# A change to a kernel

A Trainium2 kernel in raw Bass. Each change is traced through the code before it is run; then its result is given, and at the end why.

## The inputs

From the reference program:

~~~python
D_MODEL = 1024
BATCH = 1
SEQ = 512
DEPTH = 2
D_CONV = D_MODEL
CONV_WIDTH = 3
RET_HEADS = 4
RET_QK_DIM = 128
RET_V_DIM = 256
RET_QK = RET_HEADS * RET_QK_DIM
RET_V = RET_HEADS * RET_V_DIM
CHUNK = 128
ROPE_BASE = 10000.0
D_FF = 4 * D_MODEL
EPS = 1e-6
MAX_START = 1024
IN_SIZES = (D_CONV, D_CONV, D_CONV, RET_QK, RET_QK, RET_V, RET_V, D_MODEL, D_MODEL)
D_IN = 3 * D_CONV + 2 * RET_QK + 2 * RET_V + 2 * D_MODEL
DEPTH_2 = 1
GRID_W = 64
CTX_LEN = 256
N_MIXERS = 2
N_MOD = 6
NORM_EPS = 1e-6
NA_HEADS = 16
NA_HEAD_DIM = D_MODEL // NA_HEADS
NA_WIN_H = 8
NA_WIN_W = 16
HY_FILTER_WIDTH = 64
HY_EMB_DIM = 33
HY_BANDS = (HY_EMB_DIM - 1) // 2
HY_SHORT_WIDTH = 3
HY_DECAY_TARGET = 1e-2
HY_SHORT_DECAY_PCT = 0.3
HY_LONG_DECAY_PCT = 1.5
D_FF_2 = 2816
FFN_CONV_WIDTH = 3
_drawn_inputs = setup_inputs
def setup_inputs(seed=0):
    out = dict(first_inputs(seed))
    for name, value in second_inputs(seed + 1).items():
        if name != "x":
            out[name + "_2"] = value
    return out
def setup_inputs(seed=0):
    import zlib
    import numpy as np
    out = dict(_drawn_inputs(seed))
    spreads = {}
    factors = {'ret_norm': 6.576,
     'norm_final': 2.727,
     'l0_norm1_2': 7.842,
     'l0_na_q_gain_2': 8.0,
     'l0_na_k_gain_2': 8.0,
     'l0_na_rpb_2': 8.0,
     'l0_ffn_conv_b_2': 31.567,
     'l0_norm2_2': 8.0}
    for name, (base, spread) in spreads.items():
        noise = np.random.default_rng([zlib.crc32(name.encode()), seed]).standard_normal(out[name].shape)
        drawn = base * np.exp(spread * noise) if base else spread * noise
        out[name] = __import__('jax').numpy.asarray(drawn.astype(out[name].dtype))
    for name, factor in factors.items():
        out[name] = (out[name] * factor).astype(out[name].dtype)
    return out
~~~

## The kernel

This version passes the check below. Parts that the changes do not touch are left out, as marked.

~~~python
from contextlib import ExitStack
import numpy as np
import concourse.bass as bass
from concourse import mybir
F32 = mybir.dt.float32
F32R = mybir.dt.float32r
I32 = mybir.dt.int32
ACT = mybir.ActivationFunctionType
ALU = mybir.AluOpType
AX_X = mybir.AxisListType.X
P = 128
D = 1024
DT = D // P
S = 512
# ... lines 15 to 18 left out
RH, RQK, RV = 4, 128, 256
TOK = S // P
# ... lines 21 to 54 left out
MOD_TILES = 6 * DT
MOD_LAYER = MOD_TILES // DEPTH
MOD_GROUP = MOD_LAYER // FF_GROUPS
MOD_CTX = 2 * DT * MOD_GROUP // MOD_TILES
MOD_REST = MOD_GROUP - MOD_CTX
MOD_GROUPS = MOD_TILES // MOD_GROUP
MOD_ORDER = [t for g in range(MOD_GROUPS) for t in
             [g * MOD_CTX + s for s in range(MOD_CTX)] + [2 * DT + g * MOD_REST + s for s in range(MOD_REST)]]
CTX = 256
GRID_W, GRID_H = 64, S // 64
NH, HD = 16, 64
WIN = 16
CT = CTX // P
# ... lines 68 to 93 stand in the diff
MASKED = 1e30
BIG = 3e38
FF2 = 2816
FF2_T = FF2 // P
FF2_GROUPS = [8, 8, 6]
ATT_JOB = DEPTH * LAYER_JOBS
# ... lines 100 to 114 left out
PAR_KG = PAR_QG + 1
# ... lines 116 to 118 left out
PAR_BCTX = PAR_BMOD + 2 * MOD_TILES
PAR_FREQ = PAR_BCTX + 4 * DT
PAR_COND = PAR_FREQ + 1
PARAMS = -(-(PAR_COND + 2 * DT) // 8) * 8
HALF_PI = float(np.pi / 2)
PI_LOW = 3.1415925
INV_2PI = float(1.0 / (2.0 * np.pi))
TWO_PI_1 = 6.28125
TWO_PI_2 = 1.9350051879882812e-03
TWO_PI_3 = float(2 * np.pi - 6.28125 - 1.9350051879882812e-03)
ROUND_MAGIC = 12582912.0
def build(nc, x, ctx_in, weights, mod_weights, params, positions, decay, key_mask, rpb, block_ones, ident, out):
# ... lines 131 to 133 left out
    with ctx:
        sem = lambda name: ctx.enter_context(nc.semaphore(name))
        KB = 1024
        base = -(-nc.sbuf_base // 64) * 64
        def at(name, offset, shape, dt=F32):
            return nc.alloc_sbuf_tensor_at(name, [P, *shape], dt, offset=base + offset)
# ... lines 140 to 142 left out
        X = at("X", 0, [DT, S])
# ... lines 144 to 152 left out
        par = at("par", 204 * KB, [PARAMS])
        ones = at("ones", 204 * KB + 4 * PARAMS, [P])
        mod = at("mod", 204 * KB + 4 * PARAMS + 512, [2 * MOD_TILES])
        cond = at("cond", 204 * KB + 4 * PARAMS + 512 + 8 * MOD_TILES, [DT, 2])
        eps = at("eps", 204 * KB + 4 * PARAMS + 512 + 8 * MOD_TILES + 64, [1])
        small = at("small", 204 * KB + 4 * PARAMS + 512 + 8 * MOD_TILES + 96, [8])
        mod_ctx = at("mod_ctx", 204 * KB + 4 * PARAMS + 512 + 8 * MOD_TILES + 320, [4 * DT])
        E = at("E", 104 * KB, [4, S])
        ROOT, SUMSQ = 2, 3
# ... lines 162 to 165 left out
        V_hi = at("V_hi", 80 * KB, [TOK, RH * RV], F32R)
        V_lo = at("V_lo", 96 * KB, [TOK, RH * RV], F32R)
        z_pos = at("z_pos", 124 * KB, [S], I32)
        z = at("z", 48 * KB, [2, S + 4])
        HC_hi = at("HC_hi", 80 * KB, [DT, CTX], F32R)
        HC_lo = at("HC_lo", 88 * KB, [DT, CTX], F32R)
        HC_lo_f = at("HC_lo_f", 88 * KB, [DT, CTX])
        ctx_sb = at("ctx_sb", 96 * KB, [DT, CTX])
# ... lines 174 to 203 stand in the diff
        w_hi_ready = sem("w_hi_ready")
        w_lo_ready = sem("w_lo_ready")
        jobs_done = sem("jobs_done")
        bank_free = sem("bank_free")
        tiles_ready = sem("tiles_ready")
        v_banks = sem("v_banks")
# ... lines 210 to 239 left out
        item_ready = sem("item_ready")
        v_mm = sem("v_mm")
        v_ready = sem("v_ready")
        bias_ready = sem("bias_ready")
        s_ready = sem("s_ready")
        min_ready = sem("min_ready")
# ... lines 246 to 252 stand in the diff
        conv_ready = sem("conv_ready")
        out_stored = sem("out_stored")
        block = ctx.enter_context(nc.Block())
        @block.sync
        def _(sp):
            sp.dma_start(X[:, :, :], x).then_inc(in_loaded, 16)
# ... lines 259 to 269 left out
        def _(pool):
            def low(n, q):
                pool.wait_ge(w_hi_ready, n + 1)
                nc.gpsimd.tensor_tensor(w_lo[:, q, :], w_raw[:, q, :], w_hi[:, q, :].bitcast(F32),
                                        ALU.subtract).then_inc(w_lo_ready, 1)
            def low_rounds(first, last):
                with pool.Fori(first, last) as i:
# ... lines 277 to 280 left out
            with pool.Fori(0, QUARTERS // 2) as b:
                for half in range(2):
                    for s in range(QT_JOBS):
                        low(b * (2 * QT_JOBS) + (ATT_JOB + half * QT_JOBS + s), (half * QT_JOBS + s) % RING)
                    for hh in range(QT_HEADS):
                        head = b * (2 * QT_HEADS) + (half * QT_HEADS + hh)
                        side = hh % 2
# ... lines 288 to 295 stand in the diff
                                toeplitz[:, side, t:t + n], ALU.subtract)
                        last.then_inc(bias_ready, 1)
            low_rounds(WO_ROUND, ROUNDS)
        @block.tensor
        def _(pe):
            def product(dst, w, xs, start, stop):
                for a, (l, r) in enumerate(((0, 0), (0, 1), (1, 0))):
                    mm = nc.tensor.matmul(dst, w[l], xs[r], start=start and a == 0, stop=stop and a == 2)
                return mm
            def job(n, q, hi, lo, tiles, kt=DT):
                pe.wait_ge(w_lo_ready, n + 1)
                pe.wait_ge(bank_free, n + 1)
                for k in range(kt):
                    if tiles is not None:
                        pe.wait_ge(tiles_ready, tiles + (k + 1))
                    mm = product(ps[:, q, :], (w_hi[:, q, k * P:(k + 1) * P], w_lo[:, q, k * P:(k + 1) * P]),
                                 (hi[:, k, :], lo[:, k, :]), k == 0, k == kt - 1)
                mm.then_inc(jobs_done, 1)
            def jobs(n0, count, hi, lo, tiles, kt=DT, before=None):
                with pe.Fori(0, count // RING) as i:
                    for q in range(RING):
                        if before is not None and q == 0:
                            pe.wait_ge(*before)
                        job(n0 + i * RING + q, q, hi, lo, tiles, kt)
# ... lines 320 to 323 left out
            def value_jobs(n0, tiles):
                for i in range(V_JOBS // RING):
                    pe.wait_ge(w_lo_ready, n0 + (i + 1) * RING)
                    for t in range(TOK):
                        n = n0 + i * RING + t
                        pe.wait_ge(bank_free, n + 1)
                        for k in range(DT):
                            mm = product(
# ... lines 332 to 334 left out
                        if t < TOK - 1:
                            mm.then_inc(v_banks, 1)
                    mm.then_inc(jobs_done, RING)
            def attention(L):
                pe.wait_ge(tiles_ready, L * LAYER_TILES + TILE_OG)
                def scores(u):
                    h, j = divmod(u, TOK)
                    if u >= 2:
                        pe.wait_ge(st_ready, L * 16 + (u - 1))
                    k_tile = slice(j * P, (j + 1) * P)
                    product(ps[:, 4 + u % 2, 0:S - j * P], (A_hi[:, RH + h, k_tile], A_lo[:, RH + h, k_tile]),
                            (A_hi[:, h, j * P:S], A_lo[:, h, j * P:S]), True, True).then_inc(sc_ready, 1)
                def values(u):
                    h, j = divmod(u, TOK)
# ... lines 349 to 352 left out
                    for t in range(2):
                        v = slice((2 * h + t) * P, (2 * h + t + 1) * P)
                        mm = product(ps[:, O_BANK + t, j * P:S], (V_hi[:, j, v], V_lo[:, j, v]),
                                     (ST[:, u % 3, 0, 0:n], ST[:, u % 3, 1, 0:n]), j == 0, j == TOK - 1)
                    mm.then_inc(pv_done, 1)
# ... lines 358 to 362 left out
                units = RH * TOK
                scores(0)
                for u in range(units):
                    if u + 1 < units:
                        scores(u + 1)
                    values(u)
                    if u % TOK == 1 and u > TOK:
                        variance(u // TOK - 1)
# ... lines 371 to 375 left out
            with pe.Fori(0, DEPTH) as L:
# ... lines 377 to 398 left out
                with pe.Fori(0, FF_GROUPS // 2) as g2:
                    for half, (hi, lo) in enumerate(((A_hi, A_lo), (C_hi, C_lo))):
# ... lines 401 to 403 left out
                        jobs(ng + DT, DT, hi, lo, tiles + TILE_FF + g2 * (2 * DT) + half * DT)
# ... lines 405 to 408 left out
                        for s in range(MOD_CTX):
                            mm = nc.tensor.matmul(ps[:, MOD_BANK, bass.ds((g * MOD_CTX + s + MOD_LAYER) * 2, 2)],
                                                  ctx_acc[:, s, :], ones[:, 0:2], start=True, stop=True)
                        mm.then_inc(mod_used, 1)
# ... lines 413 to 415 left out
            nc.tensor.matmul(ps[:, MOD_BANK, 0:CTX], ones[:, :], ctx_sum[:, :], start=True,
                             stop=True).then_inc(ctx_ms_ready, 1)
            def quarter(b, half):
# ... lines 419 to 422 left out
                def head_sums(i):
                    width = CTX if i in (2, 4) else S
# ... lines 425 to 427 left out
                    nc.tensor.matmul(ps[:, 4 + i % 2, 0:width], block_sb[:, :], prob[:, i % 2, 0:width],
                                     start=True, stop=True).then_inc(hn_ready, 1)
                def ctx_keys(s, t):
                    q = slot(s)
                    pe.wait_ge(w_lo_ready, n0 + (s + 1))
                    for k in range(DT):
                        pe.wait_ge(hc_ready, k + 1)
                        mm = product(ps[:, 6 + t, 0:CTX],
                                     (w_hi[:, q, k * P:(k + 1) * P], w_lo[:, q, k * P:(k + 1) * P]),
                                     (HC_hi[:, k, :], HC_lo[:, k, :]), k == 0, k == DT - 1)
                    mm.then_inc(kc_mm, 1)
                def values():
                    pe.wait_ge(w_lo_ready, n0 + QT_JOBS)
                    pe.wait_ge(item_ready, item0 + 2)
                    q = slot(2 * QT_TILES)
                    for tile in range(7):
                        if tile == 4:
                            pe.wait_ge(hn_root, item0 + ITEMS)
                            pe.wait_ge(kc_read, (b * 2 + half) * QT_TILES + 2)
                        for k in range(DT):
                            if tile < len(V_STARTS):
                                toks = slice(V_STARTS[tile], V_STARTS[tile] + P)
                                w = (H_hi[:, k, toks], H_lo[:, k, toks])
                            else:
                                toks = slice((tile - 5) * P, (tile - 4) * P)
                                w = (HC_hi[:, k, toks], HC_lo[:, k, toks])
                            mm = product(ps[:, 4 + tile // 2, (tile % 2) * V_COLS:(tile % 2 + 1) * V_COLS], w,
                                         [x[:, q:q + 2, k * P:(k + 1) * P] for x in (w_hi, w_lo)], k == 0, k == DT - 1)
                        if tile % 2:
                            mm.then_inc(v_mm, 1)
                    mm.then_inc(jobs_done, 2)
# ... lines 459 to 472 left out
                values()
                unit0 = (b * 2 + half) * QT_UNITS
                head0 = (b * 2 + half) * QT_HEADS
                pe.wait_ge(item_ready, item0 + ITEMS)
                pe.wait_ge(v_ready, (b * 2 + half) * 4 + 4)
                def scores(u):
# ... lines 479 to 519 stand in the diff
                    quarter(b, half)
            jobs(WO_ROUND * RING, DT, A_hi, A_lo, None)
            norm_sum(2 * DEPTH + 2)
            n, tile = FF2_ROUND * RING, ATT_TILE + 2 * DT
            for g, kt in enumerate(FF2_GROUPS):
                hi, lo = ((A_hi, A_lo), (B_hi, B_lo))[g % 2]
                jobs(n, 2 * kt, H_hi, H_lo, ATT_TILE + DT)
                jobs(n + 2 * kt, DT, hi, lo, tile, kt)
# ... lines 528 to 530 left out
        def _(act):
# ... lines 532 to 534 left out
            def ahead(r, q):
# ... lines 536 to 541 left out
                nc.scalar.activation(w_hi[:, s, :], w_raw[:, s, :], ACT.Copy).then_inc(w_hi_ready, 1)
# ... lines 543 to 557 left out
            def root(v):
                act.wait_ge(ms_ready, v + 1)
                nc.scalar.activation(E[:, ROOT, :], ps[:, NORM_BANK, :], ACT.Sqrt, bias=eps[:, :],
                                     scale=1.0 / D).then_inc(rt_ready, 1)
# ... lines 562 to 565 left out
            for q in range(RING - 1):
                act.wait_ge(w_loaded[q], 16)
                nc.scalar.activation(w_hi[:, q, :], w_raw[:, q, :], ACT.Copy).then_inc(w_hi_ready, 1)
            with act.Fori(0, DEPTH) as L:
# ... lines 570 to 572 left out
                for h in range(RH):
                    act.wait_ge(pv_done, L * (RH * TOK) + TOK * (h + 1))
                    for t in range(2):
                        nc.scalar.activation(Clf[:, 2 * h + t, :], ps[:, O_BANK + t, :], ACT.Copy)
# ... lines 577 to 579 left out
                    nc.scalar.activation(Af[:, h, :], ps[:, h, :], ACT.Sqrt, bias=eps[:, :],
                                         scale=1.0 / RV).then_inc(dev_ready, 1)
# ... lines 582 to 584 left out
                def conv_in(r, i, s):
                    if s % 3 == 0:
                        evacuate(r, s % RING, ACT.Copy, Cf[:, s % RING, :])
# ... lines 588 to 602 left out
            act.dma_start(ident_sb[:, :], ident).then_inc(late_loaded, 16)
            for side in range(2):
                act.dma_start(toeplitz[:, side, :], rpb[side]).then_inc(toep_loaded[side], 16)
# ... lines 606 to 608 left out
            nc.scalar.activation(ctx_root[:, :], ps[:, MOD_BANK, 0:CTX], ACT.Sqrt, bias=eps[:, :],
                                 scale=1.0 / D).then_inc(ctx_rt_ready, 1)
            def quarter(b, half):
                r0 = b * (2 * QT_JOBS // RING) + ATT_ROUND
                item0 = b * (2 * ITEMS) + half * ITEMS
                unit0 = (b * 2 + half) * QT_UNITS
# ... lines 615 to 617 left out
                def squares(i):
                    s, is_ctx = ((0, False), (1, False), (2, True), (2, False), (3, True), (3, False))[i]
                    if is_ctx:
                        t = s - 2
                        act.wait_ge(kc_mm, (b * 2 + half) * QT_TILES + (t + 1))
                        src, width = ps[:, 6 + t, 0:CTX], CTX
                    else:
                        r, q = place(s)
                        act.wait_ge(jobs_done, r * RING + (q + 1 + RING))
                        src, width = ps[:, q, :], S
                    if i >= 2:
                        act.wait_ge(hn_ready, item0 + (i - 1))
                    nc.scalar.activation(prob[:, i % 2, 0:width], src, ACT.Square).then_inc(sq_ready, 1)
                def head_roots(i):
                    width = CTX if i in (2, 4) else S
                    act.wait_ge(hn_ready, item0 + (i + 1))
                    if i >= 2:
                        act.wait_ge(item_ready, item0 + (i - 1))
# ... lines 636 to 649 stand in the diff
                squares(1)
                head_roots(0)
                squares(2)
                head_roots(1)
                ahead(*place(2))
                squares(3)
                head_roots(2)
                squares(4)
                head_roots(3)
                squares(5)
                head_roots(4)
                head_roots(5)
# ... lines 662 to 671 stand in the diff
                        act.wait_ge(bias_ready, head + 1)
                        act.dma_start(toeplitz[:, side, :], rpb[head + 2]).then_inc(toep_loaded[side], 16)
            with act.Fori(0, QUARTERS // 2) as b:
                for half in range(2):
                    quarter(b, half)
            phase(WO_ROUND, DT // RING)
            root(2 * DEPTH + 2)
            r, m0 = FF2_ROUND, 0
            for g, kt in enumerate(FF2_GROUPS):
                def gate(r, i, s):
# ... lines 682 to 685 left out
                    nc.scalar.activation(gated[:, t, 1:S + 1], ps[:, s, :], ACT.Copy).then_inc(ev_ready, 1)
                    m = i * 2 + (m0 + t)
                    act.wait_ge(conv_ready, m + 1)
                    nc.scalar.activation(conv[:, t, :], conv[:, t, :], ACT.Gelu,
                                         bias=par[:, bass.ds(m + PAR_CB2, 1)]).then_inc(ev_ready, 1)
# ... lines 691 to 701 left out
        def _(dve):
            fence = dve.drain
            V = nc.vector
            def split(whole, hi, lo, ready=tiles_ready):
                fence()
                V.tensor_copy(hi, whole)
                fence()
                V.tensor_tensor(lo, whole, hi.bitcast(F32), ALU.subtract).then_inc(ready, 1)
# ... lines 710 to 713 left out
            def sum_squares(m, first):
                fence()
                V.tensor_tensor(E[:, 0, :], X[:, m, :], X[:, m, :], ALU.mult)
                fence()
                if first:
                    return V.tensor_copy(E[:, SUMSQ, :], E[:, 0, :])
                return V.tensor_tensor(E[:, SUMSQ, :], E[:, SUMSQ, :], E[:, 0, :], ALU.add)
            def norm(v, gain):
                dve.wait_ge(rt_ready, v + 1)
                V.reciprocal(E[:, ROOT, :], E[:, ROOT, :])
                fence()
                for m in range(DT):
                    V.scalar_tensor_tensor(out=Hlf[:, m, :], in0=X[:, m, :], scalar=gain(m),
                                           in1=E[:, ROOT, :], op0=ALU.mult, op1=ALU.mult)
                    split(Hlf[:, m, :], H_hi[:, m, :], H_lo[:, m, :])
            def add_to_stream(r, i, q, squares=False, first=False):
                job_done(r, q)
                m = i * RING + q
                add = V.tensor_tensor(X[:, m, :], X[:, m, :], ps[:, q, :], ALU.add)
                add.then_inc(bank_free, 1)
                if squares:
                    return sum_squares(m, first)
# ... lines 736 to 743 left out
            fence()
            V.tensor_scalar(Cf[:, 0, :], Cf[:, 0, :], par[:, PAR_FREQ:PAR_FREQ + 1], None, ALU.mult)
            for which, shift in ((0, 0.25), (1, 0.0)):
                fence()
                V.tensor_scalar(Cf[:, 1, :], Cf[:, 0, :], INV_2PI, shift, ALU.mult, ALU.add)
                fence()
                V.tensor_scalar(Cf[:, 1, :], Cf[:, 1, :], ROUND_MAGIC, None, ALU.add)
                fence()
                V.tensor_scalar(Cf[:, 1, :], Cf[:, 1, :], -ROUND_MAGIC, None, ALU.add)
                fence()
                V.scalar_tensor_tensor(out=Cf[:, 2, :], in0=Cf[:, 1, :], scalar=-TWO_PI_1, in1=Cf[:, 0, :],
                                       op0=ALU.mult, op1=ALU.add)
                fence()
                V.scalar_tensor_tensor(out=Cf[:, 3, :], in0=Cf[:, 1, :], scalar=-TWO_PI_2, in1=Cf[:, 2, :],
                                       op0=ALU.mult, op1=ALU.add)
                fence()
                V.scalar_tensor_tensor(out=Cf[:, 2, :], in0=Cf[:, 1, :], scalar=-TWO_PI_3, in1=Cf[:, 3, :],
                                       op0=ALU.mult, op1=ALU.add)
                fence()
                if which == 0:
                    V.tensor_scalar(Cf[:, 2, :], Cf[:, 2, :], HALF_PI, None, ALU.add)
                    fence()
# ... lines 766 to 773 left out
            with dve.Fori(0, DEPTH) as L:
# ... lines 775 to 788 left out
                for i in range(V_JOBS // RING):
                    for t in range(TOK):
                        if t < TOK - 1:
                            dve.wait_ge(v_banks, (L * (V_JOBS // RING) + i) * (TOK - 1) + (t + 1))
                        else:
                            job_done(r + (JOB_V // RING + i), t)
                        bank = ps[:, t, :].rearrange("p (h v) -> p h v", v=RV)
# ... lines 796 to 803 left out
                        cols = slice(i * 512, (i + 1) * 512)
                        split(Cf[:, 0, :], V_hi[:, t, cols], V_lo[:, t, cols])
                for u in range(RH * TOK):
                    h, j = divmod(u, TOK)
                    n = S - j * P
                    dve.wait_ge(sc_ready, L * (RH * TOK) + (u + 1))
                    if u >= 3:
                        dve.wait_ge(pv_done, L * (RH * TOK) + (u - 2))
# ... lines 812 to 834 left out
                with dve.Fori(0, DT // RING) as i:
                    for t in range(RING):
# ... lines 837 to 857 left out
                        split(Blf[:, m, :], B_hi[:, m, :], B_lo[:, m, :])
                with dve.Fori(0, PAIR_JOBS // RING) as i:
                    for q in range(0, RING, 2):
# ... lines 861 to 864 left out
                        fence()
                        V.tensor_tensor(Alf[:, m, :], Cf[:, 4, :], Alf[:, m, :], ALU.add)
                        split(Alf[:, m, :], A_hi[:, m, :], A_lo[:, m, :])
# ... lines 868 to 872 left out
                def ff_up(n_ev, hi, lo, lo_f):
                    with dve.Fori(0, DT // RING) as i:
                        for q in range(RING):
# ... lines 876 to 878 left out
                            split(lo_f[:, m, :], hi[:, m, :], lo[:, m, :])
# ... lines 880 to 889 left out
                def mod_sums(g):
                    dve.wait_ge(mod_loaded, (L * FF_GROUPS + g + 1) * 16)
                    for who, tiles, acc in ((1, MOD_CTX, ctx_acc[:, :, :]), (0, MOD_GROUP, mod_w[:, :, 0:P])):
                        V.tensor_scalar(acc, mod_w[:, 0:tiles, 0:P], cond[:, 0, who:who + 1], None, ALU.mult)
                        for k in range(1, DT):
                            fence()
                            last = V.scalar_tensor_tensor(out=acc, in0=mod_w[:, 0:tiles, k * P:(k + 1) * P],
                                                          scalar=cond[:, k, who:who + 1], in1=acc,
                                                          op0=ALU.mult, op1=ALU.add)
# ... lines 899 to 907 left out
                V.tensor_tensor(mod[:, bass.ds(lanes, 2 * MOD_LAYER)], ps[:, MOD_BANK, 0:2 * MOD_LAYER],
                                par[:, bass.ds(lanes + PAR_BMOD, 2 * MOD_LAYER)], ALU.add)
                lanes = L * (2 * DT)
                V.tensor_tensor(mod_ctx[:, bass.ds(lanes, 2 * DT)], ps[:, MOD_BANK, 2 * MOD_LAYER:2 * MOD_LAYER + 2 * DT],
                                par[:, bass.ds(lanes + PAR_BCTX, 2 * DT)], ALU.add)
            def by_column(ap):
                return ap.rearrange("p (r c) -> p c r", c=GRID_W)
            def in_columns(ap):
                return ap.rearrange("p (c r) -> p c r", r=GRID_H)
# ... lines 917 to 931 left out
            for a, (which, who, gain) in enumerate(((SC1, 0, PAR_N1), (SC1, 1, PAR_N1), (SC2, 0, PAR_N2))):
                fence()
                tiles = MOD_CTX if which < 2 else MOD_REST
                V.scalar_tensor_tensor(out=gains[:, a * DT:(a + 1) * DT].rearrange("p (g s) -> p g s", s=tiles),
                                       in0=all_of(which, who), scalar=1.0,
                                       in1=par[:, gain:gain + DT].rearrange("p (g s) -> p g s", s=tiles),
                                       op0=ALU.add, op1=ALU.mult)
            V.tensor_scalar(gains[:, 3 * DT:3 * DT + 1], par[:, PAR_QG:PAR_QG + 1], -HD ** -0.5, None, ALU.mult)
            dve.wait_ge(rt_ready, 2 * DEPTH + 1)
            V.reciprocal(E[:, ROOT, :], E[:, ROOT, :])
            fence()
# ... lines 943 to 945 left out
                last = sum_squares(m, m == 0)
            last.then_inc(ss_ready, 1)
            dve.wait_ge(late_loaded, 16 * LATE)
            V.tensor_tensor(ctx_sq[:, :, :].rearrange("p k t -> p (k t)"), ctx_sb[:, :, :].rearrange("p k t -> p (k t)"),
                            ctx_sb[:, :, :].rearrange("p k t -> p (k t)"), ALU.mult)
            fence()
# ... lines 952 to 957 stand in the diff
                dve.wait_ge(rt_ready, v + 1)
                V.reciprocal(E[:, ROOT, :], E[:, ROOT, :])
                fence()
                for m in range(DT):
                    src, rstd, dst = X[:, m, :], E[:, ROOT, :], Hlf[:, m, :]
                    if columns_order:
                        src, rstd, dst = by_column(src), by_column(rstd), in_columns(dst)
                    V.scalar_tensor_tensor(out=dst, in0=src, scalar=gains[:, gain0 + m:gain0 + m + 1], in1=rstd,
                                           op0=ALU.mult, op1=ALU.mult)
                    fence()
                    V.tensor_scalar(Hlf[:, m, :], Hlf[:, m, :], vector(shift, m), None, ALU.add)
                    split(Hlf[:, m, :], H_hi[:, m, :], H_lo[:, m, :])
            adaptive(2 * DEPTH + 1, 0, SH1, True)
            dve.wait_ge(ctx_rt_ready, 1)
            V.reciprocal(ctx_root[:, :], ctx_root[:, :])
            fence()
            for m in range(DT):
                V.scalar_tensor_tensor(out=HC_lo_f[:, m, :], in0=ctx_sb[:, m, :], scalar=gains[:, DT + m:DT + m + 1],
                                       in1=ctx_root[:, :], op0=ALU.mult, op1=ALU.mult)
                fence()
                V.tensor_scalar(HC_lo_f[:, m, :], HC_lo_f[:, m, :], vector(SH1, m, 1), None, ALU.add)
                split(HC_lo_f[:, m, :], HC_hi[:, m, :], HC_lo[:, m, :], hc_ready)
            def quarter(b, half):
                r0 = b * (2 * QT_JOBS // RING) + ATT_ROUND
                item0 = b * (2 * ITEMS) + half * ITEMS
                unit0 = (b * 2 + half) * QT_UNITS
                q_gain, k_gain = gains[:, 3 * DT:3 * DT + 1], par[:, PAR_KG:PAR_KG + 1]
# ... lines 985 to 1022 stand in the diff
                    dve.wait_ge(o_ready, (b * 2 + half) * QT_HEADS + (hh + 1))
                    V.tensor_copy(A_hi[rows, m, :], ps[rows, 2 + hh % 2, :])
                    fence()
                    V.tensor_tensor(A_lo[rows, m, :], ps[rows, 2 + hh % 2, :], A_hi[rows, m, :].bitcast(F32),
                                    ALU.subtract).then_inc(o_split, 1)
                for i in range(ITEMS):
                    item(i)
                for pair_ in range(4):
                    first, count = 2 * pair_, 2 if pair_ < 3 else 1
                    n = count * V_COLS
                    if pair_ < 3:
# ... lines 1034 to 1055 stand in the diff
                    quarter(b, half)
            for i in range(DT // RING):
                for q in range(RING):
                    m = i * RING + q
                    job_done(WO_ROUND + i, q)
                    V.scalar_tensor_tensor(out=by_column(X[:, m, :]), in0=in_columns(ps[:, q, :]), scalar=vector(G1, m),
                                           in1=by_column(X[:, m, :]), op0=ALU.mult, op1=ALU.add).then_inc(bank_free, 1)
# ... lines 1063 to 1068 left out
            for g, kt in enumerate(FF2_GROUPS):
                hi, lo, lo_f = ((A_hi, A_lo, Alf), (B_hi, B_lo, Blf))[g % 2]
                with dve.Fori(0, 2 * kt // RING) as i:
                    for t in range(2):
                        m = i * 2 + (m0 + t)
                        col = lambda tap: par[:, bass.ds(m + (PAR_CONV2 + tap * FF2_T), 1)]
                        fence()
                        dve.wait_ge(ev_ready, m * 2 + (ATT_EV + 1))
                        V.tensor_scalar(conv[:, t, :], gated[:, t, 1:S + 1], col(1), None, ALU.mult)
                        fence()
                        V.scalar_tensor_tensor(out=conv[:, t, :], in0=gated[:, t, 0:S], scalar=col(0), in1=conv[:, t, :],
                                               op0=ALU.mult, op1=ALU.add)
                        fence()
                        V.scalar_tensor_tensor(out=conv[:, t, :], in0=gated[:, t, 2:S + 2], scalar=col(2),
                                               in1=conv[:, t, :], op0=ALU.mult, op1=ALU.add).then_inc(conv_ready, 1)
# ... lines 1084 to 1087 left out
                        split(lo_f[:, k, :], hi[:, k, :], lo[:, k, :])
                r += 2 * kt // RING
                m0 += kt
                for i in range(DT // RING):
                    for q in range(RING):
                        m = i * RING + q
                        job_done(r + i, q)
                        add = V.scalar_tensor_tensor(out=X[:, m, :], in0=ps[:, q, :], scalar=vector(G2, m),
                                                     in1=X[:, m, :], op0=ALU.mult, op1=ALU.add)
                        add.then_inc(bank_free, 1)
# ... lines 1098 to 1101 left out
def columns(v):
    return np.ascontiguousarray(v.reshape(-1, P).T)
def hybrid_stream(w_in, w_conv_out, w_ret_out, w_o, w_up, w_down):
    t = tiles_of(w_in)
    conv_b, conv_c, conv_u = t[0:DT], t[DT:2 * DT], t[2 * DT:3 * DT]
    at = 3 * DT
# ... lines 1108 to 1111 left out
    both = lambda *parts: np.stack(parts, 1).reshape(-1, P, D)
# ... lines 1113 to 1116 left out
    return np.concatenate(blocks)
def decay_table():
    log_gamma = np.log1p(-np.exp2(-5.0 - np.arange(RH)))
    rel = np.arange(S)[None, :] - np.arange(P)[:, None]
    t = np.where(rel >= 0, np.exp(log_gamma[:, None, None] * np.maximum(rel, 0)), 0.0) * RQK ** -0.5
    return np.ascontiguousarray(t.transpose(1, 0, 2).astype(np.float32))
def stream_of_features(x):
    return np.ascontiguousarray(x.T.reshape(-1, P, x.shape[0]).transpose(1, 0, 2))
def attention_stream(w_qkv, w_o, w_up, w_down):
# ... lines 1126 to 1129 left out
    for i in range(QUARTERS):
        t = slice(i * QT_TILES, (i + 1) * QT_TILES)
        blocks += [q[t], k[t], v[t]]
    blocks.append(tiles_of(w_o))
    m = 0
    for kt in FF2_GROUPS:
        blocks.append(np.stack([g[m:m + kt], a[m:m + kt]], 1).reshape(-1, P, D))
        down = tiles_of(w_down[m * P:(m + kt) * P])
        blocks.append(np.pad(down, ((0, 0), (0, 0), (0, D - down.shape[2]))))
        m += kt
    return np.concatenate(blocks)
def key_masks():
# ... lines 1142 to 1150 stand in the diff
    cq, rq = np.arange(P) // GRID_H, np.arange(P) % GRID_H
    cl, rk = np.arange(REACH) // GRID_H - reach_left, np.arange(REACH) % GRID_H
    wide = np.pad(rpb, ((0, 2), (0, 0), (P // GRID_H, P // GRID_H + REACH_COLS)))
    dr = rk[None, :] - rq[:, None] + GRID_H - 1
    dc = cl[None, :] - cq[:, None] + WIN - 1 + P // GRID_H
    return np.ascontiguousarray(wide[:, dr, dc])
def parameters(a):
    layers = [np.concatenate([columns(a["norm_mix"][l]), columns(a["norm_mlp"][l]), columns(a["ret_norm"][l]),
                              columns(a["conv_w"][l].reshape(-1))], 1) for l in range(DEPTH)]
    half = RQK // 2
    freq = (np.float32(ROPE_BASE) ** (-np.arange(half, dtype=np.float32) / np.float32(half))).astype(np.float32)
    cond = np.stack([columns(a["c_2"][0]), columns(a["c_ctx_2"])], 2).reshape(P, -1)
    parts = layers + [
        columns(a["norm_final"]), columns(a["l0_norm1_2"]), columns(a["l0_norm2_2"]),
        np.tile(a["l0_na_q_gain_2"], 2)[:, None], np.tile(a["l0_na_k_gain_2"], 2)[:, None],
        columns(a["l0_ffn_conv_w_2"].reshape(-1)), columns(a["l0_ffn_conv_b_2"]),
        np.repeat(columns(a["l0_b_mod_2"])[:, MOD_ORDER], 2, axis=1),
        np.repeat(columns(a["l0_b_mod_2"])[:, :2 * DT], 2, axis=1), np.tile(freq, 2)[:, None], cond]
    p = np.concatenate(parts, 1)
    return np.pad(p, ((0, 0), (0, PARAMS - p.shape[1])))
def kernel(**inputs):
    import concourse.bacc as bacc
    from concourse.bass_utils import run_bass_kernel_spmd
    a = {k: np.asarray(v) for k, v in inputs.items()}
    blocks = [hybrid_stream(*(a[n][l] for n in ("w_in", "w_conv_out", "w_ret_out", "w_o", "w_up", "w_down")))
              for l in range(DEPTH)]
    blocks.append(attention_stream(a["l0_na_w_qkv_2"], a["l0_na_w_o_2"], a["l0_ffn_w_up_2"], a["l0_ffn_w_down_2"]))
    mod_blocks = tiles_of(a["l0_w_mod_2"])[MOD_ORDER].reshape(-1, MOD_GROUP, P, D).transpose(0, 2, 1, 3)
    head_rows = np.arange(P) // HD
    arrays = {
        "x": stream_of_features(a["x"][0]),
        "context": stream_of_features(a["ctx_2"][0]),
        "weights": np.concatenate(blocks),
        "mod_weights": np.ascontiguousarray(mod_blocks),
        "params": parameters(a),
        "positions": np.ascontiguousarray(np.broadcast_to(a["positions"], (P, S))),
# ... lines 1187 to 1189 left out
        "block_ones": (head_rows[:, None] == head_rows[None, :]).astype(np.float32),
        "identity": np.eye(P, dtype=np.float32),
    }
    nc = bacc.Bacc("TRN2", target_bir_lowering=False, num_devices=1)
    args = [nc.dram_tensor(name, v.shape, mybir.dt.from_np(v.dtype), kind="ExternalInput").ap()
            for name, v in arrays.items()]
    out = nc.dram_tensor("out", (P, DT, S), F32, kind="ExternalOutput").ap()
    build(nc, *args, out)
    got = run_bass_kernel_spmd(nc, [arrays], core_ids=[0]).results[0]["out"]
    return np.ascontiguousarray(got.transpose(2, 1, 0).reshape(1, S, D))
~~~

## The check

Each version is built for the chip and then run in the instruction-level simulator with its race detector on. The run must end, and the outputs must be finite and agree with the reference within bounds. A version can fail by a data race, a semaphore race, a deadlock, NaN or inf, wrong values, a read of memory that it has not written, or a refusal by the build. The simulator fills memory that was never written with NaN and refuses most reads of bytes that still belong to an earlier tile.

## Change 1, to the kernel above

~~~diff
--- before.py
+++ after.py
@@ -68,26 +68,24 @@
 QUARTERS = 4
 QT_TILES = DT // QUARTERS
 QT_HEADS = NH // QUARTERS
-KEY0 = [0, 64, 192, 320]
-KEYS = [192, 256, 256, 192]
+KEYS = 256
+KEY0 = [0, 64, 192, 256]
 KIND = [0, 1, 1, 2]
-KIND_KEYS = [192, 256, 192]
-MASKS = sum(KIND_KEYS)
-MASK_OFF = [0, KIND_KEYS[0], KIND_KEYS[0] + KIND_KEYS[1]]
-BIAS_OFF = [off + CTX * kind for kind, off in enumerate(MASK_OFF)]
-BIAS_LEN = MASKS + 3 * CTX
+REAL = [slice(0, 192), slice(0, KEYS), slice(64, KEYS)]
+REAL_KEYS = [s.stop - s.start for s in REAL]
+MASKS = sum(REAL_KEYS)
+MASK_OFF = [0, REAL_KEYS[0], REAL_KEYS[0] + REAL_KEYS[1]]
+UNIT_KEYS = KEYS + CTX
+BIAS_LEN = 3 * UNIT_KEYS
 REACH_COLS = 32
 REACH = REACH_COLS * GRID_H
-TOEPLITZ_OFF = [REACH - KIND_KEYS[0], 0, 0]
+TOEPLITZ_OFF = [REACH - 192, 0, 0]
 V_STARTS = [0, 64, 192, 320, 384]
 VA, VB, VC, VD, VE, VX0, VX1 = range(7)
 V_COLS = QT_TILES * P
-CHUNKS = [
-    [(0, VA, slice(0, 64)), (64, VB, slice(0, P))],
-    [(0, VB, slice(0, P)), (128, VC, slice(0, P))],
-    [(0, VC, slice(0, P)), (128, VD, slice(0, P))],
-    [(0, VD, slice(0, P)), (64, VE, slice(64, P))],
-]
+CHUNK_COLS = [[KEYS, KEYS + P, 64, 0], [KEYS, KEYS + P, 0, 128], [KEYS, KEYS + P, 128, 0], [KEYS, KEYS + P, 64, 128]]
+SHARED_V = [VB, VD]
+OWN_V = [[(VA, slice(0, 64)), (VC, slice(0, P))], [(VC, slice(0, P)), (VE, slice(64, P))]]
 QT_JOBS = 3 * QT_TILES
 QT_UNITS = QT_HEADS * TOK
 ITEMS = 3 * QT_TILES
@@ -174,30 +172,29 @@
         q_hi = at("q_hi", 96 * KB, [QT_TILES, S], F32R)
         q_lo = at("q_lo", 100 * KB, [QT_TILES, S], F32R)
         q_lo_f = at("q_lo_f", 100 * KB, [QT_TILES, S])
-        k_hi = at("k_hi", 104 * KB, [QT_TILES, S], F32R)
-        k_lo = at("k_lo", 108 * KB, [QT_TILES, S], F32R)
-        k_lo_f = at("k_lo_f", 108 * KB, [QT_TILES, S])
-        kc_hi = at("kc_hi", 112 * KB, [QT_TILES, CTX], F32R)
-        kc_lo = at("kc_lo", 114 * KB, [QT_TILES, CTX], F32R)
-        kc_lo_f = at("kc_lo_f", 114 * KB, [QT_TILES, CTX])
-        v_hi = at("v_hi", 116 * KB, [7, V_COLS], F32R)
-        v_lo = at("v_lo", 123 * KB, [7, V_COLS], F32R)
-        prob = at("prob", 130 * KB, [2, S])
-        pt_hi = at("pt_hi", 134 * KB, [S], F32R)
-        pt_lo = at("pt_lo", 136 * KB, [S], F32R)
-        head_root = at("head_root", 134 * KB, [2, S])
+        k_hi = at("k_hi", 104 * KB, [QT_TILES, S + CTX], F32R)
+        k_lo = at("k_lo", 110 * KB, [QT_TILES, S + CTX], F32R)
+        k_lo_f = at("k_lo_f", 110 * KB, [QT_TILES, S + CTX])
+        k_runs_hi = at("k_runs_hi", 104 * KB, [QT_TILES * (S + CTX) + S - CTX], F32R)
+        k_runs_lo = at("k_runs_lo", 110 * KB, [QT_TILES * (S + CTX) + S - CTX], F32R)
+        v_sb = at("v_sb", 116 * KB, [7, V_COLS])
+        prob = at("prob", 123 * KB, [3, S])
+        pt = at("pt", 129 * KB, [2, 4, 2, P])
+        head_root = at("head_root", 129 * KB, [2, S])
         toeplitz = at("toeplitz", 138 * KB, [2, REACH])
         mask_sb = at("mask_sb", 140 * KB, [MASKS])
         block_sb = at("block_sb", 140 * KB + 4 * MASKS, [P])
         ident_sb = at("ident_sb", 141 * KB + 4 * MASKS, [P])
         bias = at("bias", 192 * KB, [2, BIAS_LEN])
         ctx_sq = at("ctx_sq", 116 * KB, [DT, CTX])
-        ctx_sum = at("ctx_sum", 124 * KB, [CTX])
-        ctx_root = at("ctx_root", 125 * KB, [CTX])
+        ctx_sum = at("ctx_sum", 135 * KB, [CTX])
+        ctx_root = at("ctx_root", 136 * KB, [CTX])
         gated = at("gated", 112 * KB, [2, S + 2])
         conv = at("conv", 120 * KB, [2, S])
         gains = at("gains", 204 * KB + 4 * PARAMS + 512 + 8 * MOD_TILES + 128, [3 * DT + 8])
-        stat = at("stat", 204 * KB + 4 * PARAMS + 512 + 8 * MOD_TILES + 256, [8])
+        stat = at("stat", 204 * KB + 4 * PARAMS + 512 + 8 * MOD_TILES + 256, [12])
+        MIN, SUM, INV, IDLE = 0, 3, 6, 9
+        SCORE_BANKS, TURN_BANKS = (4, 5, 0), (6, 7, 1)
         ps = ctx.enter_context(nc.psum_tensor("ps", [P, 8, 512], F32))
         NORM_BANK, MOD_BANK, O_BANK = 4, 5, 6
         w_loaded = [sem(f"w_loaded{q}") for q in range(RING)]
@@ -246,7 +243,6 @@
         exp_ready = sem("exp_ready")
         prob_ready = sem("prob_ready")
         turned = sem("turned")
-        pt_hi_ready = sem("pt_hi_ready")
         pt_ready = sem("pt_ready")
         o_ready = sem("o_ready")
         o_split = sem("o_split")
@@ -288,8 +284,8 @@
                         pool.wait_ge(toep_loaded[side], (b * QT_HEADS + (half * QT_HEADS + hh) // 2 + 1) * 16)
                         pool.wait_ge(min_ready, head * TOK + TOK)
                         for kind in range(3):
-                            n = KIND_KEYS[kind]
-                            o = BIAS_OFF[kind]
+                            n = REAL_KEYS[kind]
+                            o = kind * UNIT_KEYS + REAL[kind].start
                             t = TOEPLITZ_OFF[kind]
                             last = nc.gpsimd.tensor_tensor(
                                 bias[:, side, o:o + n], mask_sb[:, MASK_OFF[kind]:MASK_OFF[kind] + n],
@@ -479,41 +475,42 @@
                     hh, i = divmod(u, TOK)
                     t, rows = hh // 2, slice(HD * (hh % 2), HD * (hh % 2) + HD)
                     qs = (q_hi[rows, t, i * P:(i + 1) * P], q_lo[rows, t, i * P:(i + 1) * P])
-                    n, keys = KEYS[i], slice(KEY0[i], KEY0[i] + KEYS[i])
-                    bank = 4 + u % 2
-                    product(ps[:, bank, 0:n], qs, (k_hi[rows, t, keys], k_lo[rows, t, keys]), True, True)
-                    product(ps[:, bank, n:n + CTX], qs, (kc_hi[rows, t, :], kc_lo[rows, t, :]), True,
-                            True).then_inc(s_ready, 1)
+                    step = S - KEY0[i]
+                    first = t * (S + CTX) + KEY0[i]
+                    ks = [x[rows, first:first + 2 * step].rearrange("p (a n) -> p a n", n=step)[:, :, 0:KEYS]
+                          for x in (k_runs_hi, k_runs_lo)]
+                    product(ps[:, SCORE_BANKS[u % 3], :], qs, ks, True, True).then_inc(s_ready, 1)
                 def turn(u):
-                    i = u % TOK
                     pe.wait_ge(prob_ready, unit0 + (u + 1))
-                    starts = [c[0] for c in CHUNKS[i]] + [KEYS[i], KEYS[i] + P]
-                    for c, at_col in enumerate(starts):
-                        mm = nc.tensor.transpose(ps[:, 6 + u % 2, c * P:(c + 1) * P],
-                                                 prob[:, u % 2, at_col:at_col + P], ident_sb[:, :])
+                    for c, at_col in enumerate(CHUNK_COLS[u % TOK]):
+                        mm = nc.tensor.transpose(ps[:, TURN_BANKS[u % 3], c * P:(c + 1) * P],
+                                                 prob[:, u % 3, at_col:at_col + P], ident_sb[:, :])
                     mm.then_inc(turned, 1)
-                def weigh(u):
-                    hh, i = divmod(u, TOK)
+                def weigh(pair_):
+                    hh, side = divmod(pair_, TOK // 2)
                     cols = slice((hh // 2) * P, (hh // 2 + 1) * P)
-                    pe.wait_ge(pt_ready, unit0 + (u + 1))
-                    if i == 0 and hh >= 2:
+                    pe.wait_ge(pt_ready, unit0 + 2 * pair_ + 2)
+                    if side == 0 and hh >= 2:
                         pe.wait_ge(o_split, head0 + (hh - 1))
-                    parts = [(2, VX0, slice(0, P)), (3, VX1, slice(0, P))]
-                    parts += [(c, tile, rows) for c, (_, tile, rows) in enumerate(CHUNKS[i])]
-                    for a, (c, tile, rows) in enumerate(parts):
-                        mm = product(ps[:, 2 + hh % 2, i * P:(i + 1) * P], (v_hi[rows, tile, cols], v_lo[rows, tile, cols]),
-                                     (pt_hi[rows, c * P:(c + 1) * P], pt_lo[rows, c * P:(c + 1) * P]),
-                                     a == 0, a == len(parts) - 1)
-                    if i == TOK - 1:
+                    o0 = side * 2 * P
+                    buf = pair_ % 2
+                    for c, tile in enumerate((VX0, VX1, SHARED_V[side])):
+                        nc.tensor.matmul(ps[:, 2 + hh % 2, o0:o0 + 2 * P], v_sb[:, tile, cols],
+                                         pt[:, buf, c, :, :].rearrange("p t n -> p (t n)"), start=c == 0, stop=False)
+                    for t, (tile, rows) in enumerate(OWN_V[side]):
+                        mm = nc.tensor.matmul(ps[:, 2 + hh % 2, o0 + t * P:o0 + (t + 1) * P], v_sb[rows, tile, cols],
+                                              pt[rows, buf, 3, t, :], start=False, stop=t == 1)
+                    if side == TOK // 2 - 1:
                         mm.then_inc(o_ready, 1)
                 scores(0)
+                scores(1)
                 for u in range(QT_UNITS):
-                    if u + 1 < QT_UNITS:
-                        scores(u + 1)
-                    if u:
-                        weigh(u - 1)
+                    if u + 2 < QT_UNITS:
+                        scores(u + 2)
                     turn(u)
-                weigh(QT_UNITS - 1)
+                    if u and u % 2 == 0:
+                        weigh(u // 2 - 1)
+                weigh(QT_UNITS // 2 - 1)
                 pe.wait_ge(o_split, head0 + QT_HEADS)
             with pe.Fori(0, QUARTERS // 2) as b:
                 for half in range(2):
@@ -636,14 +633,16 @@
                     nc.scalar.activation(head_root[:, i % 2, 0:width], ps[:, 4 + i % 2, 0:width], ACT.Sqrt,
                                          bias=eps[:, :], scale=1.0 / HD).then_inc(hn_root, 1)
                 def exponentials(u):
-                    n = KEYS[u % TOK] + CTX
+                    s = u % 3
                     act.wait_ge(min_ready, unit0 + (u + 1 + 2 * TOK))
-                    nc.scalar.activation(prob[:, u % 2, 0:n], prob[:, u % 2, 0:n], ACT.Exp,
-                                         bias=stat[:, u % 2:u % 2 + 1], scale=-1.0,
-                                         accum_out=stat[:, 2 + u % 2:3 + u % 2]).then_inc(exp_ready, 1)
-                def turned_hi(u):
+                    nc.scalar.activation(prob[:, s, :], prob[:, s, :], ACT.Exp,
+                                         bias=stat[:, MIN + s:MIN + s + 1], scale=-1.0,
+                                         accum_out=stat[:, SUM + s:SUM + s + 1]).then_inc(exp_ready, 1)
+                def copy_turned(u):
                     act.wait_ge(turned, unit0 + (u + 1))
-                    nc.scalar.activation(pt_hi[:, :], ps[:, 6 + u % 2, :], ACT.Copy).then_inc(pt_hi_ready, 1)
+                    nc.scalar.activation(pt[:, (u // 2) % 2, :, u % 2, :],
+                                         ps[:, TURN_BANKS[u % 3], :].rearrange("p (c n) -> p c n", n=P),
+                                         ACT.Copy).then_inc(pt_ready, 1)
                 ahead(*place(0))
                 squares(0)
                 ahead(*place(1))
@@ -662,10 +661,11 @@
                 for s in (3, 4, 5):
                     ahead(*place(s))
                 exponentials(0)
+                exponentials(1)
                 for u in range(QT_UNITS):
-                    if u + 1 < QT_UNITS:
-                        exponentials(u + 1)
-                    turned_hi(u)
+                    if u + 2 < QT_UNITS:
+                        exponentials(u + 2)
+                    copy_turned(u)
                     if u % TOK == TOK - 1:
                         head = b * (2 * QT_HEADS) + (half * QT_HEADS + u // TOK)
                         side = (u // TOK) % 2
@@ -952,6 +952,9 @@
             V.tensor_reduce(ctx_sum[:, :], ctx_sq[:, :, :].rearrange("p k t -> p t k"), AX_X,
                             ALU.add).then_inc(ctx_ss_ready, 1)
             V.memset(bias[:, :, :], 0.0)
+            fence()
+            V.memset(bias[:, :, REAL[0].stop:KEYS], MASKED)
+            V.memset(bias[:, :, 2 * UNIT_KEYS:2 * UNIT_KEYS + REAL[2].start], MASKED)
             dve.drain()
             dve.sem_inc(min_ready, 2 * TOK)
             def adaptive(v, gain0, shift, columns_order):
@@ -985,38 +988,34 @@
                 def item(i):
                     s, is_ctx = ((0, False), (1, False), (2, True), (2, False), (3, True), (3, False))[i]
                     t = s % 2
-                    whole, hi, lo = ((q_lo_f, q_hi, q_lo) if s < 2 else (kc_lo_f, kc_hi, kc_lo) if is_ctx
-                                     else (k_lo_f, k_hi, k_lo))
                     width = CTX if is_ctx else S
+                    cols = slice(S, S + CTX) if is_ctx else slice(0, S)
+                    whole, hi, lo = (a[:, t, cols] for a in ((q_lo_f, q_hi, q_lo) if s < 2 else (k_lo_f, k_hi, k_lo)))
                     n = half * QT_JOBS + s
                     src = ps[:, 6 + t, 0:CTX] if is_ctx else ps[:, n % RING, :]
                     dve.wait_ge(hn_root, item0 + (i + 1))
                     V.reciprocal(head_root[:, i % 2, 0:width], head_root[:, i % 2, 0:width])
                     fence()
-                    mul = V.scalar_tensor_tensor(out=whole[:, t, :], in0=src, scalar=q_gain if s < 2 else k_gain,
+                    mul = V.scalar_tensor_tensor(out=whole, in0=src, scalar=q_gain if s < 2 else k_gain,
                                                  in1=head_root[:, i % 2, 0:width], op0=ALU.mult, op1=ALU.mult)
                     mul.then_inc(kc_read if is_ctx else bank_free, 1)
-                    split(whole[:, t, :], hi[:, t, :], lo[:, t, :], item_ready)
+                    split(whole, hi, lo, item_ready)
                 def least(u):
                     hh, i = divmod(u, TOK)
-                    n, o = KEYS[i] + CTX, BIAS_OFF[KIND[i]]
+                    s, o = u % 3, KIND[i] * UNIT_KEYS
                     if i == 0:
                         dve.wait_ge(bias_ready, (b * 2 + half) * QT_HEADS + (hh + 1))
                     dve.wait_ge(s_ready, unit0 + (u + 1))
-                    V.memset(stat[:, 6 + u % 2:7 + u % 2], 0.0)
-                    V.tensor_tensor_reduce(prob[:, u % 2, 0:n], ps[:, 4 + u % 2, 0:n], bias[:, hh % 2, o:o + n],
-                                           1.0, BIG, ALU.add, ALU.min, stat[:, u % 2:u % 2 + 1]).then_inc(min_ready, 1)
+                    V.memset(stat[:, IDLE + s:IDLE + s + 1], 0.0)
+                    V.tensor_tensor_reduce(prob[:, s, :], ps[:, SCORE_BANKS[s], :], bias[:, hh % 2, o:o + UNIT_KEYS],
+                                           1.0, BIG, ALU.add, ALU.min, stat[:, MIN + s:MIN + s + 1]).then_inc(min_ready, 1)
                 def divide(u):
-                    n = KEYS[u % TOK] + CTX
+                    s = u % 3
                     dve.wait_ge(exp_ready, unit0 + (u + 1))
-                    V.reciprocal(stat[:, 4 + u % 2:5 + u % 2], stat[:, 2 + u % 2:3 + u % 2])
+                    V.reciprocal(stat[:, INV + s:INV + s + 1], stat[:, SUM + s:SUM + s + 1])
                     fence()
-                    V.tensor_scalar(prob[:, u % 2, 0:n], prob[:, u % 2, 0:n], stat[:, 4 + u % 2:5 + u % 2], None,
+                    V.tensor_scalar(prob[:, s, :], prob[:, s, :], stat[:, INV + s:INV + s + 1], None,
                                     ALU.mult).then_inc(prob_ready, 1)
-                def turned_lo(u):
-                    dve.wait_ge(pt_hi_ready, unit0 + (u + 1))
-                    V.tensor_tensor(pt_lo[:, :], ps[:, 6 + u % 2, :], pt_hi[:, :].bitcast(F32),
-                                    ALU.subtract).then_inc(pt_ready, 1)
                 def output(hh):
                     rows = slice(HD * (hh % 2), HD * (hh % 2) + HD)
                     m = (b * 2 + half) * QT_TILES + hh // 2
@@ -1034,22 +1033,19 @@
                         dve.wait_ge(v_mm, (b * 2 + half) * 3 + (pair_ + 1))
                     else:
                         dve.wait_ge(jobs_done, (b * 2 + half) * QT_JOBS + (ATT_JOB + QT_JOBS + RING))
-                    hi = v_hi[:, first:first + count, :].rearrange("p a v -> p (a v)")
-                    lo = v_lo[:, first:first + count, :].rearrange("p a v -> p (a v)")
-                    V.tensor_copy(hi, ps[:, 4 + pair_, 0:n])
-                    fence()
-                    V.tensor_tensor(lo, ps[:, 4 + pair_, 0:n], hi.bitcast(F32), ALU.subtract).then_inc(v_ready, 1)
+                    V.tensor_copy(v_sb[:, first:first + count, :].rearrange("p a v -> p (a v)"),
+                                  ps[:, 4 + pair_, 0:n]).then_inc(v_ready, 1)
                 dve.drain().then_inc(bank_free, 2)
                 least(0)
+                least(1)
+                divide(0)
                 for u in range(QT_UNITS):
+                    if u + 2 < QT_UNITS:
+                        least(u + 2)
                     if u + 1 < QT_UNITS:
-                        least(u + 1)
-                    divide(u)
-                    if u:
-                        turned_lo(u - 1)
-                    if u % TOK == 1 and u > TOK:
+                        divide(u + 1)
+                    if u % TOK == 2 and u > TOK:
                         output(u // TOK - 1)
-                turned_lo(QT_UNITS - 1)
                 output(QT_HEADS - 1)
             with dve.Fori(0, QUARTERS // 2) as b:
                 for half in range(2):
@@ -1142,9 +1138,9 @@
     masks = []
     for tile, kind in ((0, 0), (1, 1), (3, 2)):
         qc = tile * (P // GRID_H) + np.arange(P) // GRID_H
-        kc = (KEY0[tile] + np.arange(KEYS[tile])) // GRID_H
+        kc = (KEY0[tile] + np.arange(KEYS)) // GRID_H
         first = np.clip(qc - WIN // 2, 0, GRID_W - WIN)[:, None]
-        masks.append(np.where((kc >= first) & (kc < first + WIN), 0.0, MASKED))
+        masks.append(np.where((kc >= first) & (kc < first + WIN), 0.0, MASKED)[:, REAL[kind]])
     return np.concatenate(masks, 1).astype(np.float32)
 def toeplitz_biases(rpb):
     reach_left = WIN // 2
~~~

### Trace

1. The diff, hunk by hunk.
 - Constants: `KEYS = 256` for all units, `KEY0[3]` 320→256, `REAL`, `UNIT_KEYS`, `CHUNK_COLS`, `SHARED_V`, `OWN_V`.
 - Layout: `k_hi`/`k_lo` take context columns, with `k_runs_*` as aliases. `v_sb`, three `prob` slots, double `pt`. `head_root`, `ctx_sum`, `ctx_root` move. `stat` is 12 wide; banks `(4,5,0)` and `(6,7,1)`.
 - `pt_hi_ready` removed.
 - Pool: bias offset `kind * UNIT_KEYS + REAL[kind].start`.
 - PE: `scores`, `turn`, pairwise `weigh`, two units ahead.
 - ACT: `exponentials`, `copy_turned`.
 - DVE: `MASKED` memsets, `item` slices, `least`, `divide`, one `v_sb` copy, new loop.
 - Host: masks sliced by `REAL`.

2. Space. `k_hi` is 2·768·4 = 6144 B, 104–110 KB, and `k_lo` is 110–116. `v_sb` is 7·256·4 = 7 KB, 116–123. `prob` is 6 KB, 123–129. `pt` is 2·4·2·128·4 = 8192 B, 129–137. `head_root` is 129–133 and `toeplitz` starts at 138. `bias` is 2·1536·4 = 12288 B, 192–204 KB, ending exactly at `par`. `stat` covers +256 to +304 and `mod_ctx` starts at +320; `gains` ends at +256. These printed neighbours fit. Other owners of 203–204 KB are in left-out lines.

3. Does the `k_runs` slice stay in bounds and select the right keys? For t=1, i=0: first=768, step=512, end=1792, which is the tensor width. Run 0 is 768..1023 and run 1 is 1280..1535, the context columns of t=1. For t=1, i=3: first=1024, step=256, runs 1024..1279 and 1280..1535, end 1536. For t=0, i=2: first=192, step=320, runs 192..447 and 512..767. The highest element used is 1535, so the tail shared with `k_lo` or `v_sb` is never read. `item` writes `slice(0,S)` and `slice(S,S+CTX)` before `item_ready` reaches item0+6, which PE waits for. The 512 fp32 outputs fill exactly one bank.

4. Do the probability chunks match V rows? Unit 0: column 64 is token 64, VB; column 0 with rows 0:64 is tokens 0..63, VA. Unit 1 (KEY0 64): column 0 is VB and 128 is token 192, VC. Unit 2 (KEY0 192): 128 is token 320, VD; 0 is VC. Unit 3 (KEY0 256): 64 is 320, VD; 128 is token 384, VE, rows 64: giving 448..511. Real keys are covered once each. The 64 extra keys lie at columns 192:256 of kind 0 and 0:64 of kind 2. `V.memset(... MASKED)` fills 192:256 and 1024:1088 after a fence. Pool writes 0:192, 512:768 and 1088:1280, never those gaps. With scale -1.0 the exponential there is zero, so the full-width sum is right. The Toeplitz offset for kind 0 stays 64, and kind 2 begins at 320 = 384−64, offset 0.

5. Is the pairwise accumulation sound? The VX0 matmul starts over 256 columns; VX1 and the shared tile add. The own tiles add with `start=False` on 128 columns each, where the bits are already set. Side 1's start clears the bank's bits, but the Trainium skill's PSUM page says only bits are cleared, not data, so side 0's finished columns 0..255 survive; nothing adds to them later. The missing stop on t=0 has no hardware effect by the same page. `v_sb` and `pt` are both F32, with equal partition ranges 0:64 or 64:128. Between the two half-row forms in one bank PE waits for `pt_ready` from a copy whose transposes PE issued after the earlier form.

6. Can `scores(u+2)` overwrite a score bank being read? `scores` has no wait of its own. At u=1 it writes unit 3 to bank 4, last unit 0; `turn(0)` already waited for `prob_ready` 1, behind `least(0)` and `divide(0)`. At u=7, unit 9 takes bank 4 from unit 6, covered by `turn(6)`. At u=13, unit 15 follows `turn(12)`. Bank 0 first use, unit 2: all items were read, because PE waited for `item_ready` item0+6; banks 4–7 are covered by `v_ready` 4.

7. Turn banks: `turn(3)` reuses bank 6 of unit 0. `weigh(0)` at u=2 waited for `pt_ready` 2, so copies 0 and 1 are finished. `turn(4)` reuses bank 7 of unit 1, covered by that same wait. `turn(15)` needs copy 12; `weigh(6)` at u=14 waited for 14. That closes both parities.

8. `pt` reuse: copies 4 and 5 write buffer 0, read by `weigh(0)`. Copy 4 waits for `turned` 5; `turn(4)` follows `weigh(0)` on PE, and the TensorE page states that matmuls complete in program order. Copy 14 writes buffer 1; `weigh(5)` at u=12 precedes `turn(14)`. The next quarter's `head_root` overlays `pt`, but `head_roots(0)` waits for `hn_ready` from a PE matmul behind `weigh(7)`. In the other direction, copy 0 comes after DVE passed all items.

9. `prob` and `stat`: `least(3)` overwrites slot 0. It waits for `s_ready` 4, from `scores(3)`, issued after `turn(0)`. `least(15)` similarly follows `turn(12)`. `exponentials(3)` writes SUM slot 0 after `least(3)`, which DVE issues after `divide(0)`; PE's `turn(0)` wait also orders that divide's completion. MIN slot 0 was read by exponential 0 before `divide(0)` could begin. The IDLE column keeps its own slot. In the next quarter `squares` writes slots 0 and 1 after ACT waited for all 16 turns.

10. Deadlock? Start: PE issues 0,1,2 and waits for divide 0; DVE does least 0, least 1, divide 0; ACT has exp 0. Then least 2, divide 1; PE scores 3; ACT exp 3, copy 1; PE turn 2 and `weigh(0)` at 2. Output 0 is reached at DVE u=6 and needs `weigh(1)` from PE u=4. `weigh(4)` at PE u=10 needs `o_split` +1, supplied at DVE u=6. `weigh(6)` at u=14 needs +2, from DVE u=10; output 2 at u=14 needs `weigh(5)` from PE u=12. The tail `weigh(7)` needs copy 15, then output 3. `least(8)` needs head 2's bias: ACT issues its DMA after copy 3, and Pool's `min_ready` 12 is met by least 3. No cycle appears.

11. Moved context buffers: could squares at 123–127 hit a live `ctx_root`? It now lies at 136–137, so only late copies to `pt` touch it; those follow the items, after DVE's last read. `ctx_sq` ends at 124 and is reduced before `adaptive` releases H tiles, hence before `squares(0)`. The `ctx_sum` write at 135 follows `rt_ready` 2·DEPTH+1; the hybrid-phase owner of those bytes is left out.

12. Counts: `min_ready` still gets 8 plus one per unit, `v_ready` four per quarter, `bank_free` unchanged, `pt_ready` one per unit now from ACT alone. Single fp32 products in place of split ones lose no precision class.

13. No fault is found. The riskiest new access is `copy_turned` writing `pt` while a pair may be weighed; `act.wait_ge(turned, unit0 + (u + 1))` closes it through PE order. The residual doubt is hidden aliases and how the simulator treats the split group. The forecast is a pass.

Verdict before the run: it passes the check (chance of passing: 84 in 100).

### Result

The version read memory that it had not written, or went out of bounds.

~~~text
RuntimeError: Attempt to read data for sbuf tensor k_runs_hi_97 (id: 54) accessed memory that's potentially conflicting with
  - k_hi_94 (line 137, 
~~~

## Trying a fix

The message, cut after `(line 137,`, refuses a read through `k_runs_hi_97` (id 54) of bytes that conflict with `k_hi_94`. The change allocates both at 104 KB. In `item`, the split writes `k_hi`; nothing ever writes `k_runs_hi`. `scores` then reads `k_runs_hi`, so waiting for `item_ready` cannot make those bytes its own. Step 3 checked bounds and order but not the name used. `k_runs_lo` over `k_lo` has the same slip. The repair must read each tensor through the name that wrote it. Simply widening `k_hi` to 1792 elements would run it 1 KB into `k_lo`. A flat tensor of 1536 suffices if the t=1 view starts `step - KEYS` columns early and drops them: at i=0 it spans 512..1535 and selects 768..1023 and 1280..1535.

~~~diff
--- before.py
+++ after.py
@@ -173,9 +173,7 @@
         q_lo = at("q_lo", 100 * KB, [QT_TILES, S], F32R)
         q_lo_f = at("q_lo_f", 100 * KB, [QT_TILES, S])
-        k_hi = at("k_hi", 104 * KB, [QT_TILES, S + CTX], F32R)
-        k_lo = at("k_lo", 110 * KB, [QT_TILES, S + CTX], F32R)
-        k_lo_f = at("k_lo_f", 110 * KB, [QT_TILES, S + CTX])
-        k_runs_hi = at("k_runs_hi", 104 * KB, [QT_TILES * (S + CTX) + S - CTX], F32R)
-        k_runs_lo = at("k_runs_lo", 110 * KB, [QT_TILES * (S + CTX) + S - CTX], F32R)
+        k_hi = at("k_hi", 104 * KB, [QT_TILES * (S + CTX)], F32R)
+        k_lo = at("k_lo", 110 * KB, [QT_TILES * (S + CTX)], F32R)
+        k_lo_f = at("k_lo_f", 110 * KB, [QT_TILES * (S + CTX)])
         v_sb = at("v_sb", 116 * KB, [7, V_COLS])
         prob = at("prob", 123 * KB, [3, S])
@@ -477,7 +475,8 @@
                     qs = (q_hi[rows, t, i * P:(i + 1) * P], q_lo[rows, t, i * P:(i + 1) * P])
                     step = S - KEY0[i]
-                    first = t * (S + CTX) + KEY0[i]
-                    ks = [x[rows, first:first + 2 * step].rearrange("p (a n) -> p a n", n=step)[:, :, 0:KEYS]
-                          for x in (k_runs_hi, k_runs_lo)]
+                    lead = step - KEYS if t else 0
+                    first = t * (S + CTX) + KEY0[i] - lead
+                    ks = [x[rows, first:first + 2 * step].rearrange("p (a n) -> p a n", n=step)[:, :, lead:lead + KEYS]
+                          for x in (k_hi, k_lo)]
                     product(ps[:, SCORE_BANKS[u % 3], :], qs, ks, True, True).then_inc(s_ready, 1)
                 def turn(u):
@@ -990,6 +989,7 @@
                     t = s % 2
                     width = CTX if is_ctx else S
-                    cols = slice(S, S + CTX) if is_ctx else slice(0, S)
-                    whole, hi, lo = (a[:, t, cols] for a in ((q_lo_f, q_hi, q_lo) if s < 2 else (k_lo_f, k_hi, k_lo)))
+                    k0 = t * (S + CTX) + (S if is_ctx else 0)
+                    whole, hi, lo = ((a[:, t, :] for a in (q_lo_f, q_hi, q_lo)) if s < 2 else
+                                     (a[:, k0:k0 + width] for a in (k_lo_f, k_hi, k_lo)))
                     n = half * QT_JOBS + s
                     src = ps[:, 6 + t, 0:CTX] if is_ctx else ps[:, n % RING, :]
~~~

Writer and reader now share `k_hi` and `k_lo`, so no read crosses names. The t=0 views end at 1024 or below and the t=1 views all end at 1536, inside each 6 KB tensor. Addresses, byte contents, waits and counts stay as traced. The new risk is a wrong `lead`, which would give wrong values. The larger risk is a fault never reached before, such as the split accumulation in `weigh` or an overlay owned by left-out lines. Chance of passing: 77 in 100.

The patched version passed the check.

The run confirms that reading keys under the names that `item` writes satisfies the check, with the `lead` offsets in place; the patched version was not run on a chip. The patch quiets the check: the same key bytes reach the same matmuls in the same order. It gives up no overlap and no part of the change. The `k_lo` half was not tested alone. "Nothing ever writes `k_runs_hi`" holds for the printed lines.

## Why change 1 failed

The deciding rule is the check's own: most reads of bytes that still belong to an earlier tile are refused, and the run applied it to overlapping named tensors. Before the change, `scores` read `k_hi`, `k_lo`, `kc_hi` and `kc_lo`, the names that `item` had written.

On these lines a chip would not be harmed: addresses and values are identical, and PE waits for `item_ready` at `item0 + ITEMS` before `scores`. Only the checker objects.

The trace in hindsight. Step 3 went wrong where it closed on offsets and semaphore order, as if equal addresses made one tensor. `at` calls `nc.alloc_sbuf_tensor_at` once per name. Step 1 had even called the new names "aliases", and step 13 left a doubt about "hidden aliases" when this one was printed. Step 13 was therefore wrong to find no fault and to forecast a pass.

The older overlay of `k_lo_f` and `k_lo` is different: `split` reads `k_lo_f`, then writes `lo` as `k_lo` before PE reads `k_lo`. The new names had no such write.

Step 2 omitted the size of the run tensors: 1792·4 = 7168 B, so `k_runs_hi` reaches 1 KB into `k_lo` and `k_runs_lo` 1 KB into `v_sb`. Step 3's finding that reads stop at element 1535 holds. The patched version has no such tail, since its tensors end at that element.

To carry over. When a change adds a second SBUF tensor name over existing bytes to obtain another view, find the instruction that writes under that name before its first read. Matching addresses and semaphores do not satisfy this checker, though they give a chip the same data.
